# A change to a kernel

A Trainium2 kernel in raw Bass. Each change is traced through the code before it is run; then its result is given, and at the end why.

## The inputs

From the reference program:

~~~python
D_MODEL = 1024
BATCH = 1
SEQ = 512
DEPTH = 2
HEAD_DIM = 64
N_DIFF = 4
DIFF_V = 2 * HEAD_DIM
N_FOX = 8
N_SB = 8
N_BRANCH = 3
D_FF = 2816
Q_BLOCK = 128
EPS = 1e-6
SUBLN_EPS = 1e-5
A_QK = N_DIFF * 2 * HEAD_DIM
W_A = N_DIFF * DIFF_V
W_B = N_FOX * HEAD_DIM
W_C = N_SB * HEAD_DIM
IN_SIZES = (A_QK, A_QK, W_A, W_B, W_B, W_B, N_FOX, W_C, W_C, W_C, N_BRANCH * D_MODEL)
N_IN = 9 * 512 + N_FOX + N_BRANCH * D_MODEL
kernel_name = "hybrid_diff_fox_stickbreak_macaron"
_drawn_inputs = setup_inputs
def setup_inputs(seed: int = 0) -> dict:
    key = jax.random.key(seed)
    ks = jax.random.split(key, 24)
    f32 = jnp.float32
    def nrm(k, shape, fan_in):
        return jax.random.normal(k, shape, f32) * fan_in ** -0.5
    def gain(k, shape):
        return 1.0 + 0.05 * jax.random.normal(k, shape, f32)
    return {
        "x": jax.random.normal(ks[0], (BATCH, SEQ, D_MODEL), f32),
        "ffn1_norm": gain(ks[1], (DEPTH, D_MODEL)),
        "ffn1_w1": nrm(ks[2], (DEPTH, D_MODEL, D_FF), D_MODEL),
        "ffn1_w3": nrm(ks[3], (DEPTH, D_MODEL, D_FF), D_MODEL),
        "ffn1_w2": nrm(ks[4], (DEPTH, D_FF, D_MODEL), D_FF),
        "mix_norm": gain(ks[5], (DEPTH, D_MODEL)),
        "w_in": nrm(ks[6], (DEPTH, D_MODEL, N_IN), D_MODEL),
        "forget_bias": jax.random.uniform(ks[7], (DEPTH, N_FOX), f32, 1.0, 4.0),
        "diff_lq1": 0.1 * jax.random.normal(ks[8], (DEPTH, HEAD_DIM), f32),
        "diff_lk1": 0.1 * jax.random.normal(ks[9], (DEPTH, HEAD_DIM), f32),
        "diff_lq2": 0.1 * jax.random.normal(ks[10], (DEPTH, HEAD_DIM), f32),
        "diff_lk2": 0.1 * jax.random.normal(ks[11], (DEPTH, HEAD_DIM), f32),
        "diff_subln": gain(ks[12], (DEPTH, DIFF_V)),
        "proj_a": nrm(ks[13], (DEPTH, W_A, D_MODEL), W_A),
        "proj_b": nrm(ks[14], (DEPTH, W_B, D_MODEL), W_B),
        "proj_c": nrm(ks[15], (DEPTH, W_C, D_MODEL), W_C),
        "w_out": nrm(ks[16], (DEPTH, D_MODEL, D_MODEL), D_MODEL),
        "ffn2_norm": gain(ks[17], (DEPTH, D_MODEL)),
        "ffn2_w1": nrm(ks[18], (DEPTH, D_MODEL, D_FF), D_MODEL),
        "ffn2_w3": nrm(ks[19], (DEPTH, D_MODEL, D_FF), D_MODEL),
        "ffn2_w2": nrm(ks[20], (DEPTH, D_FF, D_MODEL), D_FF),
        "final_norm": gain(ks[21], (D_MODEL,)),
    }
def setup_inputs(seed=0):
    import zlib
    import numpy as np
    out = dict(_drawn_inputs(seed))
    spreads = {}
    factors = {'diff_lq1': 3.531, 'diff_lk2': 3.203}
    for name, (base, spread) in spreads.items():
        noise = np.random.default_rng([zlib.crc32(name.encode()), seed]).standard_normal(out[name].shape)
        drawn = base * np.exp(spread * noise) if base else spread * noise
        out[name] = __import__('jax').numpy.asarray(drawn.astype(out[name].dtype))
    for name, factor in factors.items():
        out[name] = (out[name] * factor).astype(out[name].dtype)
    return out
~~~

## The kernel

This version passes the check below. Parts that the changes do not touch are left out, as marked.

~~~python
from contextlib import ExitStack, contextmanager
import math
import numpy as np
import concourse.bass as bass
from concourse import mybir
F32 = mybir.dt.float32
F32R = mybir.dt.float32r
BF16 = mybir.dt.bfloat16
F16 = mybir.dt.float16
ACT = mybir.ActivationFunctionType
ALU = mybir.AluOpType
AX_X = mybir.AxisListType.X
P = 128
D_MODEL, SEQ, DEPTH, D_FF = 1024, 512, 2, 2816
HEAD = 64
N_DIFF, N_FOX, N_SB = 4, 8, 8
# ... lines 17 to 19 left out
NQ = SEQ // P
NT = 4
SCALE = 1.0 / math.sqrt(HEAD)
LN_EXP = "natural_log_exp_and_others"
NEG = -1.0e30
UNIT = 8
SLOTS = 3
QK_TILES = 18
# ... lines 28 to 42 left out
Q_OFF = [P * i * (i + 1) // 2 for i in range(NQ)]
K_OFF = [P * (j * NQ - j * (j - 1) // 2) for j in range(NQ)]
TRI = P * NQ * (NQ + 1) // 2
PT_OFF = K_OFF[:-1] + [K_OFF[-1] + P]
PT_SIZE = TRI + P
WIDE = 2 * P
# ... lines 49 to 52 left out
P_FB = P_SUBLN + DEPTH
P_WF = P_FB + DEPTH
P_END = P_WF + DEPTH * ND * N_FOX
C_IDENT, C_ONES, C_SEL = 0, P, 2 * P
# ... lines 57 to 64 stand in the diff
PLAIN_DOWN = (0, 1, *range(2, NF - 2, 2), *LATE[8:-1], NF - 2, NF - 1)
N_PLAIN = len(PLAIN_DOWN)
FIRST_PLACE = 3 * UNIT // 4
LAST_SLOT = 3
# ... lines 69 to 85 left out
    def value(self, sem, ahead=0):
# ... lines 87 to 89 left out
    def skip(self, sem, n=1):
        self.more[sem] += n
    def next(self, sem, n=1):
        self.more[sem] += n
        return self.value(sem)
    def peek(self, sem, n=1):
# ... lines 96 to 113 left out
def trunk(nc, x, stream, params, lambdas, const, const_r, const_b, out):
    ctx = ExitStack()
    with ctx:
        def sb(name, cols, dt=F32):
            return ctx.enter_context(nc.sbuf_tensor(name, [P, cols], dt))
# ... lines 119 to 123 left out
        QK = 2 * O_LO
        PT_HI = QK + QK_TILES * SEQ
        PT_LO = PT_HI + PT_SIZE
        AREA = PT_LO + PT_SIZE
        assert AREA >= NF * 2 * SEQ
        M_HI, M_LO, SPARE = QK, QK + ND * SEQ, QK + 2 * ND * SEQ
        h = sb("h", ND * SEQ)
        u_hi = sb("u_hi", ND * SEQ, F32R)
        u_lo_whole, u_lo = sb_two("u_lo", ND * SEQ)
        w_raw = sb("w_raw", RAWS * UNIT * P)
        w_hi = sb("w_hi", PIECES * SEQ, F32R)
        w_lo_whole, w_lo = sb_two("w_lo", PIECES * SEQ)
        rstd = sb("rstd", SEQ)
        area_whole, area = sb_two("area", AREA)
        v_area_whole, v_area = sb_two("v_area", V_COLS)
        o_rest = w_raw[:, SLOTS * UNIT * P:SLOTS * UNIT * P + SEQ]
        o_whole = w_raw[:, SLOTS * UNIT * P + SEQ:RAWS * UNIT * P]
        scratch, scratch_r = sb_two("scratch", 8 * SEQ)
        bias_l = w_lo_whole[:, (PIECES - 1) * SEQ:]
# ... lines 143 to 156 stand in the diff
            return area[:, f * 2 * SEQ + SEQ:(f + 1) * 2 * SEQ]
        def half(hd):
            return slice(hd * HEAD, (hd + 1) * HEAD)
        def qk_tile(n):
            return area[:, QK + n * SEQ:QK + (n + 1) * SEQ]
        def q_twice(branch, hd):
            return qk_tile(branch % 2 * 8 + hd)
        def k_both(branch, hd):
            return qk_tile(branch % 2 * 8 + 2 + hd)
        def q_rest(branch, hd):
            return qk_tile(16 + hd if branch == 2 else branch * 8 + 4 + hd)
        def k_bias(branch, hd):
            return qk_tile(branch * 8 + 6 + hd)
        run_rounded = q_rest(0, 0)
        def val(branch, part):
            at = (2 * branch + part) * SEQ
# ... lines 173 to 175 left out
        def tile(k):
            return scratch[:, k * SEQ:(k + 1) * SEQ]
# ... lines 178 to 187 left out
        def token_sum(which, k, tail=False):
            parts = []
# ... lines 190 to 199 left out
        def whole(which, k, tail=False):
# ... lines 201 to 252 left out
        def piece_source(n, units, tail=False):
            if n == 2:
                return third_place(tail)
            which, part = ((0, 0), (1, 0), None, (0, 1), (0, 0), (0, 1), (1, 1))[n]
# ... lines 257 to 275 left out
            return (tile(4), tile(6), bias_l, rstd[:])[d % 4]
        prob = [scratch[:, 2 * SEQ:2 * SEQ + TRI], scratch[:, 2 * SEQ + TRI:2 * SEQ + 2 * TRI]]
        acc = tile(7)
        ps = ctx.enter_context(nc.psum_tensor("ps", [P, 8, SEQ], F32))
# ... lines 280 to 288 stand in the diff
        warm_set = sem("warm_set")
        lam_landed = sem("lam_landed")
        par_landed = sem("par_landed")
        small_landed = sem("small_landed")
# ... lines 293 to 300 left out
        act_done = sem("act_done")
# ... lines 302 to 322 left out
        staged = sem("staged")
        qk_hi_set = sem("qk_hi_set")
        qk_set = sem("qk_set")
        turned = sem("turned")
        v_hi_set = sem("v_hi_set")
        v_set = sem("v_set")
        rows_set = sem("rows_set")
        score_set = sem("score_set")
        max_set = sem("max_set")
# ... lines 332 to 342 stand in the diff
        o_sq = sem("o_sq")
        o_ms = sem("o_ms")
        o_rstd = sem("o_rstd")
        o_norm = sem("o_norm")
        o_hi_set = sem("o_hi_set")
# ... lines 348 to 355 left out
        block = ctx.enter_context(nc.Block())
        @block.sync
        def _(sp):
# ... lines 359 to 361 left out
            sp.dma_start(scratch[:, 5 * SEQ:6 * SEQ], lambdas).then_inc(lam_landed, 16)
# ... lines 363 to 374 left out
            sp.dma_start(scratch[:, 0:ROUNDED * P], const_r).then_inc(small_landed, 16)
            sp.dma_start(scratch[:, 1024:1024 + 2 * SEQ], const_b).then_inc(small_landed, 16)
# ... lines 377 to 468 left out
        def _(pe):
# ... lines 470 to 588 left out
            def scores(branch, hd):
# ... lines 590 to 592 left out
                elif branch == 0:
                    pe.wait_ge(exp_set, c.next(exp_set, NQ))
                for i in range(NQ):
                    pe.matmul(ps[:, SB0 + i, i * P:(i + 1) * P], ident_b, causal_b, start=True, stop=True)
                for i in range(NQ):
                    n, m = max(WIDE, (i + 1) * P), slice(i * P, (i + 1) * P)
                    dst = ps[:, SB0 + i, 0:n]
                    pe.matmul(dst, q_twice(branch, hd)[:, m], k_both(branch, hd)[:, 0:n], start=False, stop=False,
                              skip_group_check=True)
                    pe.matmul(dst, q_rest(branch, hd)[:, m], k_bias(branch, hd)[:, 0:n], start=False, stop=True,
                              skip_group_check=True).then_inc(score_set, 1)
            def turn_probs(buf):
                for i in range(NQ):
                    pe.wait_ge(prob_set, c.next(prob_set))
                    for j in range(i + 1):
                        at = Q_OFF[i] + j * P
                        last = pe.transpose(ps[:, SB0 + j, (i - j) * P:(i - j + 1) * P], prob[buf][:, at:at + P], ident)
                last.then_inc(probs_turned, 1)
            def turn_values(st):
                for j in range(NQ):
                    last = pe.transpose(ps[:, AUX, j * P:(j + 1) * P], tile(st)[:, j * P:(j + 1) * P], ident)
                last.then_inc(turned, 1)
            def wide_keys(j):
                n = max(WIDE, (NQ - j) * P)
                end = PT_OFF[j] + (NQ - j) * P
                return n, area[:, PT_HI + end - n:PT_HI + end], area[:, PT_LO + end - n:PT_LO + end]
            def weighted_whole():
                pe.wait_ge(v_set, c.next(v_set))
                pe.wait_ge(o_whole_set, c.next(o_whole_set))
                for j in range(NQ):
                    pe.wait_ge(pt_set, c.next(pt_set))
                    n, w_hi_j, w_lo_j = wide_keys(j)
                    last = three(ps[:, OB, SEQ - n:SEQ], val_block(0, 0, j), val_block(0, 1, j), w_hi_j, w_lo_j,
                                 start=j == 0, stop=j == NQ - 1)
                last.then_inc(o_mm, 1)
            def weighted(branch, hd, before=True):
# ... lines 629 to 632 left out
                elif before:
                    pe.wait_ge(o_norm, c.next(o_norm))
                for j in range(NQ):
                    pe.wait_ge(pt_set, c.next(pt_set))
                    n, w_hi_j, w_lo_j = wide_keys(j)
                    v = val_block(branch, hd, j)
                    pe.matmul(ps[:, OB, SEQ - n:SEQ], v, w_hi_j, start=j == 0, stop=False)
                    last = pe.matmul(ps[:, OB, SEQ - n:SEQ], v, w_lo_j, start=False, stop=j == NQ - 1)
                last.then_inc(o_mm, 1)
            def stick_scores(hd):
# ... lines 643 to 668 stand in the diff
            def unit(k, first_block=0, end=UNIT, first=False, before=True):
                if first_block == 0 and (k > 1 or k == 0 and before):
                    pe.wait_ge(staged, c.next(staged, 1 if k else 2))
                last = u_unit(k % 2, k % SLOTS, (first_block, end), first)
                if end == UNIT:
                    last.then_inc(unit_done, 1)
            def rest_of_tile(unit):
# ... lines 676 to 678 left out
                turn_probs(1)
# ... lines 680 to 687 left out
            def heads(before):
# ... lines 689 to 696 left out
                else:
                    unit(0, first=True, before=False)
# ... lines 699 to 705 left out
                stick_scores(0)
                unit(3, 5)
                unit(4, 0, 3)
                if before:
# ... lines 710 to 723 stand in the diff
                scores(1, 0)
                unit(7, 4, 5)
                turn_values(1)
                unit(7, 5)
                unit(8, 0, 1)
                turn_probs(0)
# ... lines 730 to 732 left out
                c.skip(exp_set, 2 * NQ)
            def mixer():
# ... lines 735 to 737 left out
                def gate(k, first_block=0, end=UNIT):
                    if (k, first_block) == (0, 0):
                        pe.wait_ge(staged, c.next(staged, 2))
# ... lines 741 to 820 left out
        wf_bank = area[:, PT_HI:PT_HI + 2 * ND * P]
        def neg_max(buf, i):
            return stat[:, 4 * buf + i:4 * buf + i + 1]
        def total(buf, i):
            return stat[:, 8 + 4 * buf + i:9 + 4 * buf + i]
        def inverse(buf, i):
            return stat[:, 16 + 4 * buf + i:17 + 4 * buf + i]
        def wf_source(layer, k):
            at = P_WF + layer * (ND * N_FOX) + k * N_FOX
# ... lines 830 to 837 stand in the diff
            return ps[:, AUX, :].rearrange("p (j e) -> p j e", j=NQ)[:, :, hd * HEAD:(hd + 1) * HEAD]
        def half_val(branch, hd, part):
            at = HEAD * (hd ^ part)
            return val(branch, hd).rearrange("p (j e) -> p j e", j=NQ)[:, :, at:at + HEAD]
# ... lines 842 to 848 stand in the diff
            def split(k, after=1, raw=None, blocks=UNIT):
                raw = k if raw is None else raw
                if after:
                    act.wait_ge(unit_done, c.next(unit_done, after))
                act.wait_ge(landed[raw], c.next(landed[raw], 16))
                hi(w_hi[:, k * UNIT * P:(k * UNIT + blocks) * P], w_raw[:, raw * UNIT * P:(raw * UNIT + blocks) * P]
                   ).then_inc(w_hi_set, 1)
            def u_part(at, gain):
                act.activation(u_hi[:, bass.ds(at, SEQ)], h[:, bass.ds(at, SEQ)], ACT.Copy, scale=times(gain)
# ... lines 858 to 862 left out
            def norm():
                act.preload_act_table_set(LN_EXP)
                act.wait_ge(ms_set, c.next(ms_set))
                act.activation(rstd[:], ps[:, 7, :], ACT.Ln, bias=cst[:, C_EPS:C_EPS + 1],
                               scale=1.0 / D_MODEL).then_inc(act_done, 1)
                act.wait_ge(act_done, c.next(act_done))
                act.activation(rstd[:], rstd[:], ACT.Exp, scale=-0.5).then_inc(rstd_set, 1)
# ... lines 870 to 872 left out
            def hidden_hi(at):
                act.wait_ge(hid_set, c.next(hid_set))
                hi(area[:, bass.ds(at, SEQ)], area_whole[:, bass.ds(at + SEQ, SEQ)]).then_inc(g_hi_set, 1)
            def scaled(k, gain, tail=False):
                act.activation(whole(SCALED, k, tail), h_half(k, 1), ACT.Copy, scale=times(gain)).then_inc(u_hi_set, 1)
            def across_hi(k, tail=False):
                act.wait_ge(sum_set, c.next(sum_set))
                hi(token_sum(ACROSS, k, tail)[0], whole(DIFF, k, tail)).then_inc(u_hi_set, 1)
            def turned_sum_hi(k, tail=False):
                act.wait_ge(sum_set, c.next(sum_set, 1 if k else 5))
                hi(token_sum(TURNED, k, tail)[0], whole(OWN, k, tail)).then_inc(u_hi_set, 1)
            def all_sum_hi(k, tail=False):
                act.wait_ge(sum_set, c.next(sum_set))
                hi(token_sum(ALL, k, tail)[0], whole(LAST, k, tail)).then_inc(u_hi_set, 1)
            def second_hi(k, tail=False):
                hi(token_half(k, 1)[0], whole(SECOND, k, tail)).then_inc(u_hi_set, 1)
            def product_done():
                act.wait_ge(unit_done, c.next(unit_done))
            def piece_hi(n, units, tail=False, at_place=None):
# ... lines 892 to 896 left out
                hi(piece(w_hi, n if at_place is None else at_place), piece_source(n, units, tail)).then_inc(w_hi_set, 1)
# ... lines 898 to 924 left out
            def hidden_sum_hi(which, k):
                act.wait_ge(sum_set, c.next(sum_set))
                hi(hidden_sum(which, k)[0], hidden_sum_whole(which, k)).then_inc(g_hi_set, 1)
# ... lines 928 to 1043 left out
            def forget(layer):
                for k in range(ND):
                    dst = wf_bank[:, k * P:(k + 1) * P].rearrange("p (r n) -> p r n", n=N_FOX)
                    last = hi(dst, wf_source(layer, k))
# ... lines 1048 to 1052 left out
                act.activation(tile(2), tile(3), ACT.Abs).then_inc(act_done, 1)
                act.wait_ge(act_done, c.next(act_done))
                act.activation(tile(2), tile(2), ACT.Exp, scale=-1.0).then_inc(act_done, 1)
                act.wait_ge(act_done, c.next(act_done))
                act.activation(tile(2), tile(2), ACT.Ln, bias=1.0).then_inc(forget_out, 1)
                act.wait_ge(forget_in, c.next(forget_in))
                hi(run_rounded, tile(4)).then_inc(forget_out, 1)
            def key_bias():
                act.wait_ge(forget_in, c.next(forget_in))
                for branch in (1, 0):
                    for hd in range(2):
                        hi(k_bias(branch, hd)[half(1 - hd), :], tile(6)[half(1 - hd), :])
            def qk_hi(branch, which, k, takes=1):
                act.wait_ge(staged, c.next(staged, takes))
                for hd in range(2):
                    src = tile(k % 2)[half(hd), :]
                    if which == 0:
                        hi(q_twice(branch, hd)[half(1 - hd), :], src)
                        last = hi(q_twice(branch, hd)[half(hd), :], src)
                    else:
                        last = hi(k_both(branch, hd)[half(hd), :], src)
                        if branch != 2:
                            last = hi(k_bias(branch, hd)[half(hd), :], src)
                last.then_inc(qk_hi_set, 1)
            def exps(buf, i):
                c.skip(score_set)
                act.wait_ge(max_set, c.next(max_set))
                act.activation(query_block(buf, i), ps[:, SB0 + i, 0:(i + 1) * P], ACT.Exp,
                               bias=neg_max(buf, i), accum_out=total(buf, i)).then_inc(exp_set, 1)
            def turned_hi(j):
# ... lines 1083 to 1109 stand in the diff
                    hi(val(0, 0), ps[:, AUX, :]).then_inc(v_hi_set, 1)
                else:
                    for hd in range(2):
                        hi(half_val(branch, hd, 0), half_tile(hd)).then_inc(v_hi_set, 1)
            def output_hi(branch, t):
                at = (t + branch * NT) * SEQ + O_HI
                if branch == 0:
                    act.wait_ge(o_norm, c.next(o_norm))
                    hi(area[:, bass.ds(at, SEQ)], tile(7)).then_inc(o_hi_set, 1)
                else:
                    act.wait_ge(o_whole_set, c.next(o_whole_set, 2))
                    hi(area[:, bass.ds(at, SEQ)], o_whole[:]).then_inc(o_hi_set, 1)
            def output_rest(hd):
                act.wait_ge(o_mm, c.next(o_mm))
                act.activation(o_rest[half(hd), :], ps[half(1 - hd), OB, :], ACT.Copy).then_inc(o_rest_set, 1)
            def output_square():
                act.wait_ge(o_mm, c.next(o_mm))
                act.activation(tile(7), ps[:, OB, :], ACT.Square).then_inc(o_sq, 1)
            def output_rstd(bank=AUX):
                act.wait_ge(o_ms, c.next(o_ms))
                act.activation(tile(7), ps[:, bank, :], ACT.Ln, bias=cst[:, C_EPS + 1:C_EPS + 2],
                               scale=1.0 / (2 * HEAD)).then_inc(act_done, 1)
                act.wait_ge(act_done, c.next(act_done))
                act.activation(tile(7), tile(7), ACT.Exp, scale=-0.5).then_inc(o_rstd, 1)
# ... lines 1134 to 1151 left out
            def heads(t, before):
                if before:
                    rest_of_tile(t, project=True)
                    qk_hi(2, 0, 0, 2)
                    turned_hi(0)
                    turned_hi(1)
                    turned_hi(2)
                    turned_hi(3)
                    qk_hi(2, 2, 1)
                    output_square()
                    split(2)
                    output_rstd()
                else:
                    split(1)
# ... lines 1166 to 1216 stand in the diff
                exps(0, 0)
                exps(0, 1)
                exps(0, 2)
# ... lines 1220 to 1222 left out
                turned_hi(0)
                turned_hi(1)
                turned_hi(2)
                turned_hi(3)
# ... lines 1227 to 1234 left out
            def mixer(layer, gain):
# ... lines 1236 to 1249 left out
                def gate(k):
                    act.wait_ge(tail_read, c.next(tail_read))
                    act.activation(plain_gates(k), first_gate(k), ACT.Sigmoid).then_inc(gate_out, 1)
                def mixed_hi(d, m):
                    act.wait_ge(m_mid, c.next(m_mid))
                    hi(area[:, M_HI + d * SEQ:M_HI + (d + 1) * SEQ], m).then_inc(m_hi_set, 1)
                def sigmoid(t):
                    act.wait_ge(gate_in, c.next(gate_in))
                    act.activation(t, t, ACT.Sigmoid).then_inc(gate_out, 1)
# ... lines 1259 to 1372 left out
            act.activation(lam[:, 4:8], lam[:, 8:12], ACT.Exp).then_inc(lam_out, 1)
# ... lines 1374 to 1377 left out
            hi(w_hi[:, 0:SEQ], w_raw[:, 0:SEQ]).then_inc(w_hi_set, 1)
            u_part(SEQ, P_GAIN + 1)
            hi(w_hi[:, SEQ:2 * SEQ], w_raw[:, SEQ:2 * SEQ]).then_inc(w_hi_set, 1)
# ... lines 1381 to 1386 left out
            for d in range(1, ND):
                if d >= 5:
                    act.wait_ge(acc_set, d - 3)
                act.activation(first_square(d), h[:, d * SEQ:(d + 1) * SEQ], ACT.Square).then_inc(sq_set, 1)
# ... lines 1391 to 1398 stand in the diff
                ffn(layer * (3 * ND) + (P_GAIN + ND))
                mixer(layer, layer * (3 * ND) + (P_GAIN + 2 * ND))
                ffn(layer * (3 * ND) + (P_GAIN + 3 * ND))
            norm()
        @block.vector
# ... lines 1404 to 1410 stand in the diff
            def split(k, raw=None, blocks=UNIT):
                dve.wait_ge(w_hi_set, c.next(w_hi_set))
                at = slice(k * UNIT * P, (k * UNIT + blocks) * P)
                raw = k if raw is None else raw
                lo(w_lo[:, at], w_raw[:, raw * UNIT * P:(raw * UNIT + blocks) * P], w_hi[:, at]).then_inc(w_set, 1)
                c.skip(w_set)
            def u_part(at, gain):
                dve.wait_ge(u_hi_set, c.next(u_hi_set))
                dve.scalar_tensor_tensor(u_lo[:, bass.ds(at, SEQ)], h[:, bass.ds(at, SEQ)], times(gain),
                                         u_hi[:, bass.ds(at, SEQ)].bitcast(F32), ALU.mult, ALU.subtract
                                         ).then_inc(u_set, 1)
            def add_square(square):
                dve.wait_ge(sq_set, c.next(sq_set))
                dve.tensor_tensor(acc, acc, square, ALU.add).then_inc(acc_set, 1)
                dve.wait_ge(acc_set, c.next(acc_set))
            def update(at, bank, factor, gain):
                dve.scalar_tensor_tensor(h[:, bass.ds(at, SEQ)], ps[:, bank, :], factor,
                                         h[:, bass.ds(at, SEQ)], ALU.mult, ALU.add).then_inc(h_set, 1)
# ... lines 1429 to 1431 left out
            def halved(at, bank):
                dve.tensor_tensor(tile(4), ps[:, bank, :], rstd[:], ALU.mult).then_inc(vec_done, 1)
                dve.wait_ge(vec_done, c.next(vec_done))
                dve.scalar_tensor_tensor(h[:, bass.ds(at, SEQ)], tile(4), 0.5, h[:, bass.ds(at, SEQ)],
                                         ALU.mult, ALU.add).then_inc(h_set, 1)
# ... lines 1437 to 1439 left out
            def plain_gate(f):
                dve.wait_ge(unit_done, c.next(unit_done))
                dve.tensor_tensor(plain_tile(f), ps[:, 2 * f, :], rstd[:], ALU.mult).then_inc(gate_in, 1)
# ... lines 1443 to 1454 left out
            def across(k, gain, tail=False):
                dve.wait_ge(u_hi_set, c.next(u_hi_set))
                dve.scalar_tensor_tensor(whole(DIFF, k, tail), h_half(k, 0), times(gain), whole(SCALED, k, tail),
                                         ALU.mult, ALU.subtract).then_inc(sum_set, 1)
                c.skip(sum_set)
            def second(k, gain, tail=False):
                dve.scalar_tensor_tensor(whole(SECOND, k, tail), h_half(k + 4, 1), times(gain), whole(SCALED, k, tail),
                                         ALU.mult, ALU.add).then_inc(sum_set, 1)
                c.skip(sum_set)
            def turned_sum(k, gain, tail=False):
                dve.wait_ge(sum_set, c.peek(sum_set, -3))
                dve.scalar_tensor_tensor(whole(OWN, k, tail), h_half(k, 0), times(gain), whole(SECOND, k, tail),
                                         ALU.mult, ALU.subtract).then_inc(sum_set, 1)
                c.skip(sum_set)
            def all_sum(k, gain, tail=False):
                dve.wait_ge(sum_set, c.peek(sum_set, -3))
                dve.scalar_tensor_tensor(whole(LAST, k, tail), h_half(k + 4, 0), times(gain), whole(OWN, k, tail),
                                         ALU.mult, ALU.add).then_inc(sum_set, 1)
                c.skip(sum_set)
            def sum_lo(parts, which, k, tail=False):
                dve.wait_ge(u_hi_set, c.next(u_hi_set))
                lo(parts[1], whole(which, k, tail), parts[0]).then_inc(u_set, 1)
            def piece_lo(n, units, tail=False, at_place=None):
                dve.wait_ge(w_hi_set, c.next(w_hi_set))
                to = n if at_place is None else at_place
                lo(piece(w_lo, to), piece_source(n, units, tail), piece(w_hi, to)).then_inc(w_set, 1)
# ... lines 1481 to 1742 left out
            def forget(layer):
                dve.wait_ge(wf_hi_set, layer + 1)
                for k in range(ND):
                    dst, hi_part = (wf_bank[:, (n + k) * P:(n + k + 1) * P].rearrange("p (r n) -> p r n", n=N_FOX)
# ... lines 1747 to 1753 left out
                dve.tensor_tensor(y, ps[:, AUX, :], rstd[:], ALU.mult).then_inc(vec_done, 1)
                dve.wait_ge(vec_done, c.next(vec_done))
                dve.tensor_scalar(y, y, par[:, bass.ds(layer + P_FB, 1)], None, ALU.add).then_inc(forget_in, 1)
                dve.wait_ge(forget_in, layer * 3 + 1)
                dve.tensor_scalar(neg, y, -1.0, 0.0, ALU.mult, ALU.max).then_inc(vec_done, 1)
                dve.wait_ge(vec_done, c.next(vec_done))
                dve.wait_ge(forget_out, layer * 2 + 1)
                dve.tensor_tensor_scan(run, soft, neg, 0.0, ALU.add, ALU.add).then_inc(forget_in, 1)
# ... lines 1762 to 1764 left out
                lo(soft, run, run_rounded).then_inc(vec_done, 1)
# ... lines 1766 to 1768 left out
                dve.scalar_tensor_tensor(bias_l, run_hi, mask(0), base_l[:], ALU.mult, ALU.add).then_inc(vec_done, 1)
                dve.wait_ge(vec_done, c.next(vec_done))
                dve.scalar_tensor_tensor(bias_l, soft, mask(1), bias_l, ALU.mult, ALU.add).then_inc(vec_done, 1)
                dve.wait_ge(vec_done, c.next(vec_done))
                stage(1, 1.0)
                dve.scalar_tensor_tensor(neg, run_hi, mask(2), base_r[:], ALU.mult, ALU.add).then_inc(vec_done, 1)
                dve.wait_ge(vec_done, c.next(vec_done))
                dve.scalar_tensor_tensor(neg, soft, mask(3), neg, ALU.mult, ALU.add).then_inc(forget_in, 1)
# ... lines 1777 to 1779 left out
            def take(k, scale):
# ... lines 1781 to 1783 left out
                dve.scalar_tensor_tensor(tile(k % 2), ps[:, k % 2, :], scale, rstd[:], ALU.mult, ALU.mult
                                         ).then_inc(staged, 1)
# ... lines 1786 to 1798 left out
            def rows(head, branch, hd):
                o = half(1 - hd)
                dve.tensor_scalar(q_rest(branch, hd)[o, :], bias_l[o, :], cst[o, bass.ds(head + C_SEL, 1)], None,
                                  ALU.mult).then_inc(rows_set, 1)
            def block_max(buf, i):
                dve.wait_ge(score_set, c.next(score_set))
                dve.reduce_max(neg_max(buf, i), ps[:, SB0 + i, 0:(i + 1) * P], AX_X, negate=True).then_inc(max_set, 1)
            def share_out(buf, i, done):
                dve.wait_ge(exp_set, c.next(exp_set))
                dve.reciprocal(inverse(buf, i), total(buf, i)).then_inc(vec_done, 1)
                dve.wait_ge(vec_done, c.next(vec_done))
                q = query_block(buf, i)
                dve.tensor_scalar(q, q, inverse(buf, i), None, ALU.mult).then_inc(done, 1)
                c.skip(done)
            def difference(i, layer):
                dve.wait_ge(vec_done, c.peek(vec_done, 0))
                dve.wait_ge(exp_set, c.next(exp_set))
                dve.reciprocal(inverse(1, i), total(1, i)).then_inc(vec_done, 1)
                dve.wait_ge(vec_done, c.next(vec_done))
                dve.tensor_scalar(inverse(1, i), inverse(1, i), lam[:, bass.ds(layer, 1)],
                                  None, ALU.mult).then_inc(vec_done, 1)
                dve.wait_ge(vec_done, c.next(vec_done))
                dve.scalar_tensor_tensor(query_block(0, i), query_block(1, i), inverse(1, i),
                                         query_block(0, i), ALU.mult, ALU.add).then_inc(prob_set, 1)
# ... lines 1823 to 1839 stand in the diff
                    lo(val(0, 1), ps[:, AUX, :], val(0, 0)).then_inc(v_set, 1)
                else:
                    dve.wait_ge(v_hi_set, c.next(v_hi_set, 2))
                    for hd in range(2):
                        last = lo(half_val(branch, hd, 1), half_tile(hd), half_val(branch, hd, 0))
                    last.then_inc(v_set, 1)
            def output_lo(branch, t, layer):
                at = (t + branch * NT) * SEQ
                src = o_whole[:]
                if branch == 0:
                    dve.wait_ge(o_rstd, c.next(o_rstd))
                    dve.scalar_tensor_tensor(tile(7), ps[:, OB, :], lam[:, bass.ds(layer + 2, 1)], tile(7),
                                             ALU.mult, ALU.mult).then_inc(o_norm, 1)
                    dve.wait_ge(o_norm, c.next(o_norm))
                    src = tile(7)
                dve.wait_ge(o_hi_set, c.next(o_hi_set))
                lo(area[:, bass.ds(at + O_LO, SEQ)], src, area[:, bass.ds(at + O_HI, SEQ)]).then_inc(o_set, 1)
            def output_whole(hd):
                dve.wait_ge(o_rest_set, c.next(o_rest_set))
# ... lines 1859 to 1890 left out
            def heads(t, layer, before):
                if before:
                    rest_of_tile(t, layer, take)
                    turned_lo(0)
                    turned_lo(1)
                    turned_lo(2)
                    turned_lo(3)
                    qk_lo(2, 0, 0)
# ... lines 1899 to 1941 stand in the diff
                block_max(0, 0)
                block_max(0, 1)
                block_max(0, 2)
                block_max(0, 3)
                share_out(0, 0, prob_set)
                share_out(0, 1, prob_set)
                share_out(0, 2, prob_set)
                share_out(0, 3, prob_set)
# ... lines 1950 to 1952 left out
                turned_lo(0)
                turned_lo(1)
                turned_lo(2)
                turned_lo(3)
# ... lines 1957 to 1973 left out
            def gate(k, waits=True):
# ... lines 1975 to 1978 left out
                dve.tensor_tensor(first_gate(k), ps[:, k, :], rstd[:], ALU.mult).then_inc(tail_read, 1)
                c.skip(tail_read)
            def plain_mix(n, bank, d, before, done=None):
                m, part = tile(4), tile(5)
                if done:
                    dve.wait_ge(done, c.next(done))
                dve.tensor_tensor(part if n else m, plain_gates(n), ps[:, bank, :], ALU.mult).then_inc(tail_read, 1)
                dve.wait_ge(tail_read, c.next(tail_read))
                if n == 1:
                    dve.tensor_tensor(m, m, part, ALU.add).then_inc(vec_done, 1)
                    dve.wait_ge(vec_done, c.next(vec_done))
                elif n == 2:
                    dve.tensor_tensor(m, m, part, ALU.add).then_inc(m_mid, 1)
                    dve.wait_ge(m_mid, before + d + 1)
            def mixed_lo(d, at, before):
                dve.wait_ge(m_hi_set, before + d + 1)
                lo(area[:, M_LO + d * SEQ:M_LO + (d + 1) * SEQ], tile(at), area[:, M_HI + d * SEQ:M_HI + (d + 1) * SEQ]
                   ).then_inc(m_set, 1)
            def gate_sums(p, n):
# ... lines 1998 to 2000 left out
                dve.tensor_tensor(gate_half(n, 0), of[1], gate_half(n, 0), ALU.add).then_inc(vec_done, 1)
                dve.tensor_tensor(gate_half(n, 1), of[2], gate_half(n, 1), ALU.add).then_inc(vec_done, 1)
                dve.tensor_tensor(up_half(n, 1), up_half(n, 1), up_half(n, 0), ALU.add).then_inc(vec_done, 1)
                dve.wait_ge(vec_done, c.next(vec_done, 3))
                dve.tensor_tensor(up_half(n, 0), of[0], rstd[:, 0:HALF], ALU.mult).then_inc(tail_read, 1)
                c.skip(tail_read)
                dve.tensor_tensor(tile(2 * n), tile(2 * n), rstd[:], ALU.mult).then_inc(gate_in, 1)
                dve.tensor_tensor(up_half(n, 1), up_half(n, 1), rstd[:, HALF:SEQ], ALU.mult).then_inc(gate_in, 1)
# ... lines 2009 to 2088 left out
            def pair_mix(bank, gates, done, n=0, mixes=None):
                m, part = tile(6), tile(7)
# ... lines 2091 to 2182 left out
            dve.tensor_tensor(pairs, SQ[:, 0:n * HEAD], SQ[:, n * HEAD:2 * n * HEAD], ALU.mult).then_inc(vec_done, 1)
# ... lines 2184 to 2187 left out
            for layer in range(DEPTH):
# ... lines 2189 to 2191 left out
                dve.tensor_scalar(lam[:, layer:layer + 1], lam[:, layer:layer + 1], -lam_init(layer), None,
                                  ALU.add).then_inc(vec_done, 1)
                dve.wait_ge(vec_done, c.next(vec_done))
                dve.tensor_scalar(lam[:, 2 + layer:3 + layer], par[:, P_SUBLN + layer:P_SUBLN + layer + 1],
                                  1.0 - lam_init(layer), None, ALU.mult).then_inc(vec_done, 1)
# ... lines 2197 to 2200 left out
            lo(w_lo[:, 0:SEQ], w_raw[:, 0:SEQ], w_hi[:, 0:SEQ]).then_inc(w_set, 1)
# ... lines 2202 to 2220 left out
            for d in range(ND):
                g = P_GAIN + 3 * DEPTH * ND + d
                dve.scalar_tensor_tensor(tile(d), h[:, d * SEQ:(d + 1) * SEQ], par[:, g:g + 1], rstd[:],
                                         ALU.mult, ALU.mult).then_inc(y_set, 1)
def constants():
    k, q = np.arange(P)[:, None], np.arange(P)[None, :]
    c = np.zeros((P, C_END), np.float32)
    c[:, C_IDENT:C_IDENT + P] = k == q
    c[:, C_ONES:C_ONES + P] = 1
    row = np.arange(P) % HEAD
# ... lines 2231 to 2236 left out
        c[:, C_MASK + g] = sign * (group == g)
    c[:, C_EPS], c[:, C_EPS + 1] = EPS, SUBLN_EPS
    r = np.zeros((P, ROUNDED * P), np.float32)
    def block(n):
# ... lines 2241 to 2249 stand in the diff
    left[(group == 2) | (group == 3)] = 1
    right[group < 2] = 1
    left[row == ALIBI_L], right[row == ALIBI_L] = -pos, 1
    left[row == ALIBI_R], right[row == ALIBI_R] = 1, pos
    return c, r, b
def weight_stream(a):
    empty = np.zeros((1, P, UNIT, P), np.float32)
    branch = {"a": 0, "b": 3 * 512, "c": 9 * 512 + N_FOX - 3 * 512}
# ... lines 2258 to 2260 left out
    def ffn(w1, w3, w2):
        both = np.stack([columns(w1, 0, NF), columns(w3, 0, NF)], 1).reshape(2 * NF, P, UNIT, P)
# ... lines 2263 to 2271 left out
    parts = []
# ... lines 2273 to 2303 left out
def lambda_rows(a):
    rows = [a[f"diff_l{x}{m}"][n] for x in "qk" for n in range(DEPTH) for m in (1, 2)]
    return np.tile(np.concatenate(rows)[None, :], (P, 1))
# ... lines 2307 to 2324 left out
~~~

## The check

Each version is built for the chip and then run in the instruction-level simulator with its race detector on. The run must end, and the outputs must be finite and agree with the reference within bounds. A version can fail by a data race, a semaphore race, a deadlock, NaN or inf, wrong values, a read of memory that it has not written, or a refusal by the build. The simulator fills memory that was never written with NaN and refuses most reads of bytes that still belong to an earlier tile.

## Change 1, to the kernel above

~~~diff
--- before.py
+++ after.py
@@ -57,8 +57,7 @@
 C_MASK = C_SEL + N_FOX + N_DIFF
 C_EPS = C_MASK + 4
 C_END = C_EPS + 2
-R_IDENT, R_CAUSAL, R_STRICT, R_NEGTRI, R_NEGONES, ROUNDED = 0, 1, 2, 3, 4, 5
-IN_BF16 = R_NEGTRI
+R_IDENT, R_CAUSAL, R_STRICT, ROUNDED = 0, 1, 2, 3
 TAIL_ORDER = (1, 2, 0)
 LATE = tuple(range(PLAIN, NF, 2))
 GROUPS = (LATE[:4], LATE[4:8])
@@ -143,14 +142,12 @@
         base_l = sb("base_l", SEQ, F16)
         base_r = sb("base_r", SEQ, F16)
         cst = sb("cst", C_END)
-        cst_b = sb("cst_b", IN_BF16 * P, BF16)
-        cst_r = sb("cst_r", (ROUNDED - IN_BF16) * P, F32R)
+        cst_b = sb("cst_b", ROUNDED * P, BF16)
         par = sb("par", P_END)
         lam = sb("lam", 16)
         stat = sb("stat", 24)
         ident, ones = (cst[:, c:c + P] for c in (C_IDENT, C_ONES))
         ident_b, causal_b, strict_b = (cst_b[:, k * P:(k + 1) * P] for k in (R_IDENT, R_CAUSAL, R_STRICT))
-        negtri_r, negones_r = (cst_r[:, (k - IN_BF16) * P:(k - IN_BF16 + 1) * P] for k in (R_NEGTRI, R_NEGONES))
         def g_hi(f):
             return area[:, f * 2 * SEQ:f * 2 * SEQ + SEQ]
         def g_lo(f):
@@ -280,9 +277,6 @@
         AUX, OB, SB0 = 2, 3, 4
         def slot(w, k, b=0):
             return w[:, (k * UNIT + b) * P:(k * UNIT + b + 1) * P]
-        def stick_bank(j):
-            spare = P if j == NQ - 1 else 0
-            return ps[:, SB0 + j, spare:spare + (NQ - j) * P]
         def sem(name):
             return ctx.enter_context(nc.semaphore(name))
         x_landed = [sem(f"x_landed{k}") for k in range(4)]
@@ -332,11 +326,11 @@
         exp_set = sem("exp_set")
         prob_set = sem("prob_set")
         probs_turned = sem("probs_turned")
-        log_set = sem("log_set")
-        sp_set = sem("sp_set")
+        keep_set = sem("keep_set")
+        beta_set = sem("beta_set")
+        run_set = sem("run_set")
         pt_hi_set = sem("pt_hi_set")
         pt_set = sem("pt_set")
-        stick_set = sem("stick_set")
         o_mm = sem("o_mm")
         o_rest_set = sem("o_rest_set")
         o_whole_set = sem("o_whole_set")
@@ -643,26 +637,14 @@
                 if hd == 0:
                     pe.wait_ge(qk_set, c.next(qk_set, 2))
                 k = k_both(2, hd)
-                for j in range(NQ):
-                    pe.matmul(stick_bank(j)[:, 0:P], ident_b, strict_b, start=True, stop=True)
-                for j in range(NQ):
-                    m, n = slice(j * P, (j + 1) * P), max(WIDE, (NQ - j) * P)
-                    dst = ps[:, SB0 + j, 0:n]
-                    pe.matmul(dst, k[:, m], q_twice(2, hd)[:, SEQ - n:], start=False, stop=False,
-                              skip_group_check=True)
-                    pe.matmul(dst, k[:, m], q_rest(2, hd)[:, SEQ - n:], start=False, stop=True,
+                for i in range(NQ):
+                    pe.matmul(ps[:, SB0 + i, i * P:(i + 1) * P], ident_b, strict_b, start=True, stop=True)
+                for i in range(NQ):
+                    n, m = max(WIDE, (i + 1) * P), slice(i * P, (i + 1) * P)
+                    dst = ps[:, SB0 + i, 0:n]
+                    pe.matmul(dst, q_twice(2, hd)[:, m], k[:, 0:n], start=False, stop=False, skip_group_check=True)
+                    pe.matmul(dst, q_rest(2, hd)[:, m], k[:, 0:n], start=False, stop=True,
                               skip_group_check=True).then_inc(score_set, 1)
-            def stick_sums():
-                for i in range(NQ):
-                    pe.wait_ge(pt_set, c.next(pt_set))
-                    n, *parts = wide_keys(i)
-                    for j in range(i + 1):
-                        width = max(WIDE, (NQ - j) * P)
-                        for part in parts:
-                            last = pe.matmul(ps[:, SB0 + j, width - n:width], negtri_r if i == j else negones_r,
-                                             part, start=False, stop=i == NQ - 1, skip_group_check=True)
-                        if i == NQ - 1:
-                            last.then_inc(stick_set, 1)
             def diff_norm(bank=AUX):
                 pe.wait_ge(o_sq, c.next(o_sq))
                 pe.matmul(ps[:, bank, :], ones, tile(7), start=True, stop=True).then_inc(o_ms, 1)
@@ -710,14 +692,14 @@
                     pe.wait_ge(o_rstd, c.next(o_rstd))
                 unit(4, 3, 6)
                 turn_values(0)
-                stick_sums()
+                turn_probs(0)
                 unit(4, 6)
                 unit(5, 0, 4)
                 weighted(2, 0, before)
                 stick_scores(1)
                 unit(5, 4)
                 unit(6, 0, 7)
-                stick_sums()
+                turn_probs(0)
                 unit(6, 7)
                 unit(7, 0, 4)
                 weighted(2, 1)
@@ -830,8 +812,6 @@
             return par[:, bass.ds(at, N_FOX)].unsqueeze(1).broadcast_to([P, P // N_FOX, N_FOX])
         def keys(part, j):
             return area[:, part + PT_OFF[j]:part + PT_OFF[j] + (NQ - j) * P]
-        def key_block(buf, j):
-            return prob[buf][:, K_OFF[j]:K_OFF[j] + (NQ - j) * P]
         def query_block(buf, i):
             return prob[buf][:, Q_OFF[i]:Q_OFF[i] + (i + 1) * P]
         def half_tile(hd):
@@ -842,7 +822,7 @@
         @block.scalar
         def _(act):
             c = Counts(act, [sum_set, *landed, unit_done, act_done, h_set, ms_set, gate_in, hid_set, forget_in,
-                             staged, turned, score_set, max_set, probs_turned, sp_set, stick_set, o_mm, o_ms,
+                             staged, turned, score_set, max_set, probs_turned, o_mm, o_ms,
                              o_whole_set, o_norm, tail_read, m_mid])
             def hi(dst, src):
                 return act.activation(dst, src, ACT.Copy)
@@ -1083,27 +1063,11 @@
                 if j == 0:
                     act.wait_ge(probs_turned, c.next(probs_turned))
                 hi(keys(PT_HI, j), ps[:, SB0 + j, 0:(NQ - j) * P]).then_inc(pt_hi_set, 1)
-            def stick_logs(step):
-                if step < NQ:
-                    act.wait_ge(score_set, c.next(score_set))
-                    act.activation(key_block(0, step), stick_bank(step), ACT.Abs).then_inc(act_done, 1)
-                if 0 <= step - 1 < NQ:
-                    act.wait_ge(act_done, c.next(act_done))
-                    k = key_block(0, step - 1)
-                    act.activation(k, k, ACT.Exp, scale=-1.0).then_inc(act_done, 1)
-                if 0 <= step - 2 < NQ:
-                    act.wait_ge(act_done, c.next(act_done))
-                    act.activation(key_block(1, step - 2), key_block(0, step - 2), ACT.Ln, bias=1.0
-                                   ).then_inc(log_set, 1)
-            def softplus_hi(j):
-                act.wait_ge(sp_set, c.next(sp_set))
-                hi(keys(PT_HI, j), key_block(1, j)).then_inc(pt_hi_set, 1)
-            def stick_exp(j):
-                act.wait_ge(stick_set, c.next(stick_set))
-                act.activation(key_block(0, j), stick_bank(j), ACT.Exp).then_inc(act_done, 1)
-            def stick_hi(j):
-                act.wait_ge(act_done, c.next(act_done))
-                hi(keys(PT_HI, j), key_block(0, j)).then_inc(pt_hi_set, 1)
+            def stick_sigmoids(i):
+                act.wait_ge(score_set, c.next(score_set))
+                z = ps[:, SB0 + i, 0:(i + 1) * P]
+                act.activation(query_block(1, i), z, ACT.Sigmoid, scale=-1.0).then_inc(keep_set, 1)
+                act.activation(query_block(0, i), z, ACT.Sigmoid).then_inc(beta_set, 1)
             def values_hi(branch):
                 act.wait_ge(turned, c.next(turned))
                 if branch == 0:
@@ -1166,51 +1130,33 @@
                     qk_hi(2, 2, 1)
                     key_bias()
                     split(2)
-                stick_logs(0)
-                stick_logs(1)
-                stick_logs(2)
-                stick_logs(3)
-                stick_logs(4)
-                stick_logs(5)
-                softplus_hi(0)
-                softplus_hi(1)
-                softplus_hi(2)
+                act.preload_act_table(ACT.Sigmoid)
+                stick_sigmoids(0)
+                stick_sigmoids(1)
+                stick_sigmoids(2)
+                stick_sigmoids(3)
                 split(0)
-                softplus_hi(3)
                 values_hi(2)
                 if before:
                     output_hi(0, t - 1)
-                stick_exp(0)
-                stick_exp(1)
-                stick_exp(2)
-                stick_exp(3)
-                stick_hi(0)
+                turned_hi(0)
+                turned_hi(1)
+                turned_hi(2)
+                turned_hi(3)
                 split(1)
-                stick_hi(1)
-                stick_hi(2)
-                stick_hi(3)
                 qk_hi(1, 0, 3, 2)
-                stick_logs(0)
                 output_rest(0)
-                stick_logs(1)
-                stick_logs(2)
-                stick_logs(3)
-                stick_logs(4)
-                stick_logs(5)
-                softplus_hi(0)
-                softplus_hi(1)
-                softplus_hi(2)
-                softplus_hi(3)
+                stick_sigmoids(0)
+                stick_sigmoids(1)
+                stick_sigmoids(2)
+                stick_sigmoids(3)
+                act.preload_act_table_set(LN_EXP)
                 qk_hi(1, 2, 4)
                 split(2)
-                stick_exp(0)
-                stick_exp(1)
-                stick_exp(2)
-                stick_exp(3)
-                stick_hi(0)
-                stick_hi(1)
-                stick_hi(2)
-                stick_hi(3)
+                turned_hi(0)
+                turned_hi(1)
+                turned_hi(2)
+                turned_hi(3)
                 split(0)
                 output_rest(1)
                 output_hi(2, t)
@@ -1391,8 +1337,7 @@
                 if d == 4:
                     split(2, after=0)
             act.wait_ge(small_landed, 16 * 2)
-            hi(cst_b[:], scratch[:, 0:IN_BF16 * P])
-            hi(cst_r[:], scratch[:, IN_BF16 * P:ROUNDED * P])
+            hi(cst_b[:], scratch[:, 0:ROUNDED * P])
             hi(base_l[:], scratch[:, 1024:1024 + SEQ])
             hi(base_r[:], scratch[:, 1024 + SEQ:1024 + 2 * SEQ]).then_inc(const_set, 1)
             for layer in range(DEPTH):
@@ -1404,7 +1349,7 @@
         def _(dve):
             c = Counts(dve, [w_hi_set, w_set, sum_set, snap_set, unit_done, vec_done, h_set, sq_set, acc_set, u_hi_set,
                              rstd_set, gate_out, g_hi_set, qk_hi_set,
-                             v_hi_set, score_set, exp_set, log_set, pt_hi_set, o_rstd, o_norm, o_rest_set, o_hi_set,
+                             v_hi_set, score_set, exp_set, keep_set, beta_set, run_set, pt_hi_set, o_rstd, o_norm, o_rest_set, o_hi_set,
                              proj_mm, tail_read, prob_set, qk_set])
             def lo(dst, src, hi_part):
                 return dve.tensor_tensor(dst, src, hi_part.bitcast(F32), ALU.subtract)
@@ -1823,17 +1768,19 @@
             def turned_lo(j):
                 dve.wait_ge(pt_hi_set, c.next(pt_hi_set))
                 lo(keys(PT_LO, j), ps[:, SB0 + j, 0:(NQ - j) * P], keys(PT_HI, j)).then_inc(pt_set, 1)
-            def stick_softplus(j):
+            def stick_runs(i):
                 c.skip(score_set)
-                dve.wait_ge(log_set, c.next(log_set))
-                k = key_block(1, j)
-                dve.scalar_tensor_tensor(k, stick_bank(j), 0.0, k, ALU.max, ALU.add).then_inc(sp_set, 1)
-            def softplus_lo(j):
-                dve.wait_ge(pt_hi_set, c.next(pt_hi_set))
-                lo(keys(PT_LO, j), key_block(1, j), keys(PT_HI, j)).then_inc(pt_set, 1)
-            def stick_lo(j):
-                dve.wait_ge(pt_hi_set, c.next(pt_hi_set))
-                lo(keys(PT_LO, j), key_block(0, j), keys(PT_HI, j)).then_inc(pt_set, 1)
+                dve.wait_ge(keep_set, c.next(keep_set))
+                n = (i + 1) * P
+                back = query_block(1, i)[:, ::-1]
+                dve.tensor_tensor_scan(back, back, ones[:, 0:1].broadcast_to([P, n]), 1.0, ALU.mult, ALU.mult
+                                       ).then_inc(run_set, 1)
+            def stick_weights(i):
+                dve.wait_ge(beta_set, c.next(beta_set))
+                dve.wait_ge(run_set, c.next(run_set))
+                n = (i + 1) * P
+                taken = query_block(0, i)[:, 0:n - 1]
+                dve.tensor_tensor(taken, taken, query_block(1, i)[:, 1:n], ALU.mult).then_inc(prob_set, 1)
             def values_lo(branch):
                 if branch == 0:
                     dve.wait_ge(v_hi_set, c.next(v_hi_set))
@@ -1899,43 +1846,43 @@
                 qk_lo(2, 2, 1)
                 take(2, 1.0)
                 split(2)
-                stick_softplus(0)
-                stick_softplus(1)
-                stick_softplus(2)
-                stick_softplus(3)
-                softplus_lo(0)
-                softplus_lo(1)
-                softplus_lo(2)
-                softplus_lo(3)
+                stick_runs(0)
+                stick_runs(1)
+                stick_weights(0)
+                stick_runs(2)
+                stick_weights(1)
+                stick_runs(3)
+                stick_weights(2)
+                stick_weights(3)
                 if before:
                     output_lo(0, t - 1, layer)
                 take(3, SCALE)
                 values_lo(2)
-                stick_lo(0)
-                stick_lo(1)
-                stick_lo(2)
-                stick_lo(3)
+                split(0)
+                turned_lo(0)
+                turned_lo(1)
+                turned_lo(2)
+                turned_lo(3)
                 take(4, 1.0)
-                split(0)
                 split(1)
                 output_whole(0)
                 qk_lo(1, 0, 3)
-                stick_softplus(0)
-                stick_softplus(1)
-                stick_softplus(2)
-                stick_softplus(3)
-                softplus_lo(0)
-                softplus_lo(1)
-                softplus_lo(2)
+                stick_runs(0)
+                stick_runs(1)
+                stick_weights(0)
+                stick_runs(2)
+                stick_weights(1)
+                stick_runs(3)
+                stick_weights(2)
+                stick_weights(3)
                 take(5, 1.0)
-                softplus_lo(3)
                 rows(t * 2, 1, 0)
                 qk_lo(1, 2, 4)
                 split(2)
-                stick_lo(0)
-                stick_lo(1)
-                stick_lo(2)
-                stick_lo(3)
+                turned_lo(0)
+                turned_lo(1)
+                turned_lo(2)
+                turned_lo(3)
                 take(6, SCALE)
                 split(0)
                 output_whole(1)
@@ -2241,9 +2188,7 @@
         return r[:, n * P:(n + 1) * P]
     block(R_IDENT)[:] = k == q
     block(R_CAUSAL)[:] = np.where(q > k, NEG, 0)
-    block(R_STRICT)[:] = np.where(k >= q, NEG, 0)
-    block(R_NEGTRI)[:] = np.where(k >= q, -1, 0)
-    block(R_NEGONES)[:] = -1
+    block(R_STRICT)[:] = np.where(q >= k, NEG, 0)
     pos = np.arange(SEQ)
     b = np.zeros((P, 2 * SEQ), np.float32)
     left, right = b[:, :SEQ], b[:, SEQ:]
~~~

### Trace

1. Hunks in order.
   - Constants: `ROUNDED` goes from 5 to 3. R_NEGTRI, R_NEGONES and IN_BF16 go.
   - SBUF: `cst_b` becomes `ROUNDED * P` columns; `cst_r` and its two views go.
   - `stick_bank` goes. Semaphores `log_set`, `sp_set`, `stick_set` go; `keep_set`, `beta_set`, `run_set` come.
   - PE: stick scores become query-major in banks SB0+i; `stick_sums` becomes `turn_probs(0)`, twice.
   - ACT: Counts list; `stick_sigmoids` into prob[1] and prob[0]; table preloads; the order of `heads`.
   - DVE: Counts list; `stick_runs` (reversed scan), `stick_weights`; the order of `heads`, with `split(0)` and `take(5)` moved.
   - Host: the strict mask is transposed.

2. Constants. IN_BF16 was 3, so `cst_b` keeps 384 columns and loses nothing. The DMA `scratch[:, 0:ROUNDED * P]` now moves 384 columns from `r`, built as `ROUNDED * P` wide. `hi(cst_b[:], scratch[:, 0:ROUNDED * P])` reads exactly those. SBUF shrinks. No printed line still names a removed constant; left-out lines cannot be checked.

3. Score layout. `ps[:, SB0+i, i*P:(i+1)*P]` receives ident.T @ strict, so rows are queries and columns keys. `np.where(q >= k, NEG, 0)` has k as row and q as column, so key >= query is masked. That is the strict rule. For i=0, n is 256: columns 0..127 accumulate onto the mask, and 128..255 have clear bits and are overwritten, never read. For i=1, n is 256 with the mask at 128..255. For i=3, n is 512 with the mask at 384..511. The start matmul of each bank precedes both score matmuls, as the Trainium skill's PSUM page asks for an accumulation group. The operands are the old products with stationary and moving exchanged, all within 512 columns.

4. Arithmetic. `keep` is sigmoid(-z), `beta` is sigmoid(z). The scan walks `query_block(1, i)[:, ::-1]` with initial 1.0 and mult, mult by ones, giving R[k], the product of keep[m] over m >= k. Weights are beta[k]*R[k+1] for k = 0..n-2. Does the untouched column n-1 hold something wrong? It is the last key of the diagonal block, masked for every row, so beta is 0. Masked columns give keep = 1. The removed version exponentiated z_k minus the sum of softplus from k onward, which is the same quantity. The signs and the offset agree.

5. Scan operands. `back` is an fp32 SBUF view with step -1, input and output identical; each element is read before its own position is written. `ones[:, 0:1].broadcast_to([P, n])` has step 0 in the free dimension and reads `cst`. Both start at partition 0, so the quadrant warning for two SBUF inputs does not apply. Whether the slice syntax accepts `::-1` is a builder matter; the Trainium skill's Vector pages do name step -1 as a legal step.

6. DVE ordering for one head. The order is runs(0), runs(1), weights(0), runs(2), weights(1), runs(3), weights(2), weights(3). weights(0) waits run_set at 1 beyond base, weights(1) at 2, weights(3) at 4. This same-engine read after write is therefore covered by a semaphore. keep_set and beta_set each rise by 4 on ACT and are waited 4 times, and all three are in DVE's list. `c.skip(score_set)` keeps DVE's count, four per head.

7. Could `prob_set` drift, since `stick_weights` does not skip it on DVE? `difference` also increments it without a skip, and no printed DVE line waits on it. PE takes `c.next(prob_set)` four times per `turn_probs`, against four increments. The count that matters balances.

8. PSUM reuse. `turn_probs` at i writes banks SB0+j for j <= i. Does ACT still read z there? Taking i=1: prob_set 2 means weights(1) ran, which waited beta_set 2, and both sigmoids of banks 0 and 1 precede that on ACT. At i=3, bank 3 is released likewise. Sigmoids of z(2) read bank 2 while PE writes bank 0: different banks. `stick_scores(1)` starts after `weighted(2, 0)`, which waited four pt_set, each raised by `turned_lo` after its bank read, itself after `turned_hi`. `scores(1, 0)` follows `weighted(2, 1)` the same way. The collision question is closed by those waits.

9. prob memory. prob[0] is scratch 1024..2304, prob[1] 2304..3584, so tiles 0, 1 and 7 lie outside. prob[1] block 3 is 3072..3584, exactly tile(6), which `key_bias` reads. ACT reads it earlier on its strict FIFO and writes later; DVE's last touch incremented forget_in, which `key_bias` waits for. Tile(4), holding the running sum, was read by DVE before that same increment. Head 1's sigmoids overwrite both buffers after a score_set that PE raises behind its own transposes, which waited for all four weights. `exps` at branch 1 follows the same way.

10. Deadlock, head 0.
    - PE runs scores, unit 3's end and unit 4, and with `before` waits o_rstd, which ACT raised earlier. Then come turn_values and turn_probs.
    - ACT after the sigmoids: split(0) needs unit 3, values_hi needs turn_values, output_hi needs o_norm from DVE's output_lo, which follows weights(3). None of these waits on turn_probs.
    - turned_hi(0) then waits probs_turned. DVE's take(3), values_lo and split(0) precede turned_lo and depend only on units and ACT work already issued.
    - ACT's split(1) needs unit 4, finished after turn_probs. weighted(2,0) then feeds output_rest(0).

11. Deadlock, head 1. Unit 6 needs take(4) and split(0), both earlier on DVE. turn_probs needs weights(3). Unit 7 needs take(5), straight after weights(3) and before turned_lo, so `weighted(2, 1)` is reachable. `split` order on ACT and on DVE is 2, 0, 1, 2, 0 in both, so w_hi_set pairs correctly. ACT's act_done increments and waits went out in equal numbers.

12. Tile and key reuse. take(4) rewrites tile(0) after pt_hi waits that descend from probs_turned, behind turn_values on PE. take(5) rewrites tile(1) after qk_lo(1,0,3). Head 1's turned_hi overwrites PT_HI behind probs_turned, later on PE than weighted(2,0). The pad columns of `wide_keys(3)` were needed by the removed sums too; their fill is in left-out lines.

13. Tables. Between the Sigmoid preload and the LN_EXP preload, ACT issues Copy and Sigmoid only; Copy is in every set. output_rstd's Ln and Exp come before the first, `exps` after the second. Whether `preload_act_table` exists under that name is not printed.

14. Weighing. No race, count mismatch or cycle was found, and the arithmetic reproduces the old quantity. The riskiest new access is PE's transpose into banks SB0+j just read by the sigmoids; `dve.wait_ge(beta_set, c.next(beta_set))` ahead of the prob_set increment closes it. The remaining doubt is builder acceptance of the reversed view and the preload call. The forecast is a pass.

Verdict before the run: it passes the check (chance of passing: 82 in 100).

### Result

The version failed with a data race.

~~~text
RaceCondition: Single-core race (core 0)
WRITE(scratch_whole) without proper synchronization with prior op READ(scratch_whole) which is Activation instruction #422, but this WRITE is only synchronized with Activation instructions through #419.
Prior Instruction I-16947 : ACT Activation out=[dt.float32r@area_set+1571840:[[24320, 64], [1, 512]]] in=[dt.float32@scratch_whole_set+265216:[[4096, 64], [1, 512]], 0, 1, 0] func=ActivationFunctionType.Copy 
Current Instruction I-16979 : ACT Activation wait:S[score_set]>=R[Activation_tmp_16976] out=[dt.float32@scratch_whole_set+3072:[[4096, 128], [1, 512]]] in=[dt.float32@ps_set+3584:[[4096, 128], [1, 512]], 0, -1, 0] func=ActivationFunctionType.Sigmoid  update:S[keep_set]++1
~~~

## Trying a fix

The current instruction is the `keep_set` sigmoid of `stick_sigmoids(3)`: `query_block(1, 3)` begins at 2304 + 768 = 3072, which is `tile(6)`. The prior read starts at 265216 = 64 * 4096 + 3072, partition 64 of `tile(6)`. Its output offset, 1571840 = 64 * 24320 + 15360, fits `k_bias(0, 0)`, so it is the third copy of `key_bias`. Step 9 trusted program order on ACT, but the check wants a wait. No `key_bias` copy raises a semaphore, and `score_set` descends from the earlier `qk_hi`, hence #419. The removed `stick_logs` wrote `prob[1]` only after `act_done` waits; the first sigmoid line of `stick_sigmoids` dropped that cover. A repair must make ACT see `key_bias` complete. Signalling from the last copy, inside `key_bias`, covers all four reads and spares heads that never call it.

~~~diff
--- before.py
+++ after.py
@@ -1042,5 +1042,7 @@
                 for branch in (1, 0):
                     for hd in range(2):
-                        hi(k_bias(branch, hd)[half(1 - hd), :], tile(6)[half(1 - hd), :])
+                        last = hi(k_bias(branch, hd)[half(1 - hd), :], tile(6)[half(1 - hd), :])
+                last.then_inc(act_done, 1)
+                act.wait_ge(act_done, c.next(act_done))
             def qk_hi(branch, which, k, takes=1):
                 act.wait_ge(staged, c.next(staged, takes))
~~~

The last `key_bias` copy raises `act_done` once and ACT counts it once, so every later sigmoid write follows the four reads of `tile(6)`. Nothing else has to run for that wait, so no cycle arises. The count stays balanced as long as the left-out lines reach `act_done` through `c`, which is likely. The second head and the later tiles are ordered through `score_set`. What remains is a fault in the scan, the weights or the mixer that this race hid. Chance of passing: 77 in 100.

The patched version passed the check.

The pass confirms the ordering cure, balanced `act_done` counts in the simulated run, and that no hidden fault was reported; the patched version was not run on a chip. The wait also holds `split(2)` and the first three `stick_sigmoids` calls, which do not touch `tile(6)`, behind the last copy, so that overlap is given up. The forecast's remark on left-out `act_done` uses was a guess, marked likely.

## Why change 1 failed

The message gives the rule: issue order on ACT does not count as synchronization, even for a write after a read. Before the change, ACT's waits for its own Abs and Exp, issued after `key_bias`, covered those reads.

Harm on a chip is unsettled: the Trainium skill's PSUM page calls ScalarE's queue strict FIFO, and `split(2)` and six sigmoids lay between, so harm is unlikely.

The trace in hindsight. Step 9 went wrong. It found the exact overlap, "prob[1] block 3 is 3072..3584, exactly tile(6), which `key_bias` reads", and closed it with "ACT reads it earlier on its strict FIFO and writes later". Issue order was taken as completion order.

The printed code pointed the other way: `act.wait_ge(act_done, c.next(act_done))` stands between ACT's own Ln and Exp in `norm()`, while `key_bias` had no `then_inc`.

Step 11 noted that "ACT's act_done increments and waits went out in equal numbers". The count is right, eight of each in one pass of `stick_logs`, but it checked only balance, not what those self-waits had ordered.

The "No race" of step 14 fell with step 9. Step 14 ranked the transposes into the score banks as the riskiest access; that pair is not the one reported. Its doubt about the reversed view and the preload call is settled by the patched version, which keeps both and passes.

To carry over. When a change removes waits of an engine on its own semaphore, list every earlier access by that engine which those waits also covered, and look for a wait that still orders each one before a new write to the same columns, and each earlier write before a new read of them; on ACT, FIFO issue alone does not satisfy this checker.
